# A change to a kernel

A Trainium2 kernel in Tile. Each change is traced through the code before it is run; then its result is given, and at the end why.

## The reference

~~~python
import jax, jax.numpy as jnp
from jax import lax
import numpy as np
D_MODEL = 1024
BATCH = 1
SEQ = 512
DEPTH = 2
MIX_WIDTH = D_MODEL
POOL_WIDTH = MIX_WIDTH // 4
POOL_WINDOWS = (2, 4, 8, 16)
POOL_GROUPS = len(POOL_WINDOWS)
POOL_GROUP_DIM = POOL_WIDTH // POOL_GROUPS
HEAD_DIM = 64
ATTN_WIDTH = MIX_WIDTH - POOL_WIDTH
N_HEADS = ATTN_WIDTH // HEAD_DIM
DILATED_PATTERNS = ((128, 1), (512, 4), (2048, 16))
ROPE_THETA = 500000.0
ROPE_DIM = HEAD_DIM // 4
D_FF = 2816
IN_PROJ_WIDTH = POOL_WIDTH + 3 * ATTN_WIDTH
NORM_EPS = 1e-6
MASK_VALUE = -1e30
kernel_name = "hybrid_pool_dilated_attn_macaron_encoder"
def rmsnorm(x, g):
    xf = x.astype(jnp.float32)
    y = xf * lax.rsqrt(jnp.mean(xf * xf, axis=-1, keepdims=True) + NORM_EPS)
    return (y * g.astype(jnp.float32)).astype(x.dtype)
def swiglu(h, w_gate, w_up, w_down):
    return (jax.nn.silu(h @ w_gate) * (h @ w_up)) @ w_down
def rope_tables(positions):
    inv_freq = ROPE_THETA ** (-jnp.arange(0, ROPE_DIM, 2, dtype=jnp.float32) / ROPE_DIM)
    ang = positions.astype(jnp.float32)[..., None] * inv_freq
    return jnp.cos(ang)[:, :, None, :], jnp.sin(ang)[:, :, None, :]
def apply_partial_rope(t, cos, sin):
    tf = t.astype(jnp.float32)
    half = ROPE_DIM // 2
    t1, t2, rest = tf[..., :half], tf[..., half:ROPE_DIM], tf[..., ROPE_DIM:]
    rot = jnp.concatenate([t1 * cos - t2 * sin, t2 * cos + t1 * sin, rest], axis=-1)
    return rot.astype(t.dtype)
def multiscale_pool(v, pool_w, pool_scale):
    B, S, _ = v.shape
    vf = v.astype(jnp.float32).reshape(B, S, POOL_GROUPS, POOL_GROUP_DIM)
    cs = jnp.pad(lax.cumsum(vf, axis=1), ((0, 0), (1, 0), (0, 0), (0, 0)))
    pos = jnp.arange(S)
    means = []
    for g, w in enumerate(POOL_WINDOWS):
        lo = jnp.maximum(pos - w // 2, 0)
        hi = jnp.minimum(pos + w - 1 - w // 2, S - 1)
        cnt = (hi - lo + 1).astype(jnp.float32)
        means.append((cs[:, hi + 1, g] - cs[:, lo, g]) / cnt[None, :, None])
    pooled = jnp.stack(means, axis=2)
    diff = (pooled - vf).astype(v.dtype)
    y = jnp.einsum('bsgc,gcd->bsgd', diff, pool_w).reshape(B, S, POOL_WIDTH)
    return y * pool_scale
def dilated_branch(q, k, v, window, dilation):
    B, S, H, Dh = q.shape
    half = window // (2 * dilation)
    blk = half
    L = S // dilation
    nb = -(-L // blk)
    Lp = nb * blk
    def to_compressed(t):
        t = t.astype(jnp.float32).reshape(B, L, dilation, H, Dh)
        return jnp.pad(t, ((0, 0), (0, Lp - L), (0, 0), (0, 0), (0, 0)))
    def band(t):
        tp = jnp.pad(t, ((0, 0), (blk, blk), (0, 0), (0, 0), (0, 0)))
        tp = tp.reshape(B, nb + 2, blk, dilation, H, Dh)
        return jnp.concatenate([tp[:, :-2], tp[:, 1:-1], tp[:, 2:]], axis=2)
    qb = to_compressed(q).reshape(B, nb, blk, dilation, H, Dh)
    kb = band(to_compressed(k))
    vb = band(to_compressed(v))
    t_idx = jnp.arange(nb)[:, None] * blk + jnp.arange(blk)[None, :]
    j_idx = jnp.arange(nb)[:, None] * blk - blk + jnp.arange(3 * blk)[None, :]
    jj = j_idx[:, None, :]
    valid = (jnp.abs(jj - t_idx[:, :, None]) <= half) & (jj >= 0) & (jj < L)
    scale = 1.0 / np.sqrt(Dh)
    s = jnp.einsum('bnqrhd,bnkrhd->bnrhqk', qb, kb) * scale
    s = jnp.where(valid[None, :, None, None], s, MASK_VALUE)
    m = jnp.max(s, axis=-1, keepdims=True)
    p = jnp.exp(s - m)
    denom = jnp.sum(p, axis=-1)
    num = jnp.einsum('bnrhqk,bnkrhd->bnqrhd', p, vb)
    num = num.reshape(B, Lp, dilation, H, Dh)[:, :L].reshape(B, S, H, Dh)
    def stat_back(t):
        t = jnp.transpose(t, (0, 1, 4, 2, 3)).reshape(B, Lp, dilation, H)
        return t[:, :L].reshape(B, S, H)
    return num, stat_back(m[..., 0]), stat_back(denom)
def dilated_mixture_attention(q, k, v):
    branches = [dilated_branch(q, k, v, w, d) for (w, d) in DILATED_PATTERNS]
    m_all = jnp.stack([b[1] for b in branches], axis=0)
    wts = jnp.exp(m_all - jnp.max(m_all, axis=0, keepdims=True))
    num = sum(wts[i][..., None] * branches[i][0] for i in range(len(branches)))
    den = sum(wts[i] * branches[i][2] for i in range(len(branches)))
    return (num / den[..., None]).astype(q.dtype)
def setup_inputs(seed: int = 0) -> dict:
    key = jax.random.key(seed)
    ks = jax.random.split(key, 20)
    f32 = jnp.float32
    def normal(k, shape, fan_in):
        return jax.random.normal(k, shape, f32) * (fan_in ** -0.5)
    def gain(k, shape):
        return jnp.ones(shape, f32) + 0.02 * jax.random.normal(k, shape, f32)
    x = jax.random.normal(ks[0], (BATCH, SEQ, D_MODEL), f32)
    start = jax.random.randint(ks[1], (BATCH, 1), 0, 4096, dtype=jnp.int32)
    positions = start + jnp.arange(SEQ, dtype=jnp.int32)[None, :]
    return {
        "x": x,
        "positions": positions,
        "ffn1_norm": gain(ks[2], (DEPTH, D_MODEL)),
        "ffn1_w_gate": normal(ks[3], (DEPTH, D_MODEL, D_FF), D_MODEL),
        "ffn1_w_up": normal(ks[4], (DEPTH, D_MODEL, D_FF), D_MODEL),
        "ffn1_w_down": normal(ks[5], (DEPTH, D_FF, D_MODEL), D_FF),
        "mix_norm": gain(ks[6], (DEPTH, D_MODEL)),
        "w_in": normal(ks[7], (DEPTH, D_MODEL, IN_PROJ_WIDTH), D_MODEL),
        "pool_w": normal(ks[8], (DEPTH, POOL_GROUPS, POOL_GROUP_DIM, POOL_GROUP_DIM), POOL_GROUP_DIM),
        "pool_scale": gain(ks[9], (DEPTH, POOL_WIDTH)),
        "w_out": normal(ks[10], (DEPTH, MIX_WIDTH, D_MODEL), MIX_WIDTH),
        "ffn2_norm": gain(ks[11], (DEPTH, D_MODEL)),
        "ffn2_w_gate": normal(ks[12], (DEPTH, D_MODEL, D_FF), D_MODEL),
        "ffn2_w_up": normal(ks[13], (DEPTH, D_MODEL, D_FF), D_MODEL),
        "ffn2_w_down": normal(ks[14], (DEPTH, D_FF, D_MODEL), D_FF),
        "final_norm": gain(ks[15], (D_MODEL,)),
    }
def reference(x, positions, ffn1_norm, ffn1_w_gate, ffn1_w_up, ffn1_w_down, mix_norm, w_in,
              pool_w, pool_scale, w_out, ffn2_norm, ffn2_w_gate, ffn2_w_up, ffn2_w_down, final_norm):
    B, S, _ = x.shape
    cos, sin = rope_tables(positions)
    for l in range(DEPTH):
        x = x + 0.5 * swiglu(rmsnorm(x, ffn1_norm[l]), ffn1_w_gate[l], ffn1_w_up[l], ffn1_w_down[l])
        h = rmsnorm(x, mix_norm[l])
        proj = h @ w_in[l]
        v_pool = proj[..., :POOL_WIDTH]
        q = proj[..., POOL_WIDTH:POOL_WIDTH + ATTN_WIDTH].reshape(B, S, N_HEADS, HEAD_DIM)
        k = proj[..., POOL_WIDTH + ATTN_WIDTH:POOL_WIDTH + 2 * ATTN_WIDTH].reshape(B, S, N_HEADS, HEAD_DIM)
        v = proj[..., POOL_WIDTH + 2 * ATTN_WIDTH:].reshape(B, S, N_HEADS, HEAD_DIM)
        y_pool = multiscale_pool(v_pool, pool_w[l], pool_scale[l])
        q = apply_partial_rope(q, cos, sin)
        k = apply_partial_rope(k, cos, sin)
        y_attn = dilated_mixture_attention(q, k, v).reshape(B, S, ATTN_WIDTH)
        mixed = jnp.concatenate([y_pool.astype(x.dtype), y_attn.astype(x.dtype)], axis=-1)
        x = x + mixed @ w_out[l]
        x = x + 0.5 * swiglu(rmsnorm(x, ffn2_norm[l]), ffn2_w_gate[l], ffn2_w_up[l], ffn2_w_down[l])
    return rmsnorm(x, final_norm)
_drawn_inputs = setup_inputs
def setup_inputs(seed=0):
    import zlib
    import numpy as np
    out = dict(_drawn_inputs(seed))
    spreads = {}
    factors = {'ffn1_norm': 4.724,
     'mix_norm': 4.619,
     'pool_scale': 5.179,
     'ffn2_norm': 5.742,
     'final_norm': 2.864}
    for name, (base, spread) in spreads.items():
        noise = np.random.default_rng([zlib.crc32(name.encode()), seed]).standard_normal(out[name].shape)
        drawn = base * np.exp(spread * noise) if base else spread * noise
        out[name] = __import__('jax').numpy.asarray(drawn.astype(out[name].dtype))
    for name, factor in factors.items():
        out[name] = (out[name] * factor).astype(out[name].dtype)
    return out
~~~

## The kernel

This version passes the check below. Lines that stand in the diff are not repeated here, as marked.

~~~python
import math
from contextlib import ExitStack
import numpy as np
import concourse.bass as bass
import concourse.tile as tile
from concourse import mybir
from concourse._compat import with_exitstack
F32 = mybir.dt.float32
F32R = mybir.dt.float32r
I32 = mybir.dt.int32
AF = mybir.ActivationFunctionType
ALU = mybir.AluOpType
P = 128
S = 512
D = 1024
DEPTH = 2
KD = D // P
FF = 2816
NF = FF // P
HD = 64
NH = 12
NPAIR = NH // 2
AW = NH * HD
PW = 256
EPS = 1e-6
BIG = -1.0e30
PATTERNS = ((128, 1), (512, 4), (2048, 16))
POOL_WINDOWS = (2, 4, 8, 16)
INV_FREQ = [1.0, 0.1939227432012558, 0.03760603070259094, 0.007292664609849453,
            0.0014142135623842478, 0.00027424818836152554, 5.3182957344688475e-05,
            1.0313385246263351e-05]
GW = S + 3 * P
FG = (((0, 6), (6, 11)), ((11, 17), (17, 22)))
TWO_PI = 2.0 * math.pi
C1 = 6.28125
C2 = float(np.float32(np.int32(round((TWO_PI - C1) * 2.0**21)) / 2.0**21))
C3 = TWO_PI - C1 - C2
MAGIC = 1.5 * 2.0**23
SWAP = [(i + 8 if i < 8 else i - 8 if i < 16 else i) for i in range(32)]
def shape_constants():
    p = np.arange(P)
    x = np.arange(GW)
    delta = np.abs(p[:, None] + 3 * P - x[None, :])
    count = np.zeros(delta.shape, np.int64)
    for window, dil in PATTERNS:
        count += (delta <= window // 2) & (delta % dil == 0)
    bias = np.full(delta.shape, BIG, np.float64)
    bias[count > 0] = 8.0 * np.log(count[count > 0])
    pos = np.arange(S)
    icnt = np.zeros((P, 2, S), np.float32)
    for g, w in enumerate(POOL_WINDOWS):
        lo = np.maximum(pos - w // 2, 0)
        hi = np.minimum(pos + w - 1 - w // 2, S - 1)
        icnt[(g % 2) * 64:(g % 2) * 64 + 64, g // 2, :] = 1.0 / (hi - lo + 1)
    col = np.zeros((P, 2), np.float32)
    for r in range(P):
        d = r % HD
        if d < 16:
            col[r, 0] = INV_FREQ[d % 8]
            col[r, 1] = -1.0 if d < 8 else 1.0
    return bias.astype(np.float32), icnt, col, np.eye(P, dtype=np.float32)
@with_exitstack
def trunk(ctx: ExitStack, tc: tile.TileContext, a: dict):
    nc = tc.nc
# ... lines 65 to 106 stand in the diff
        nc.vector.tensor_scalar(ang, ang, col[:, 0:1], None, op0=ALU.mult)
        nc.vector.tensor_scalar(k, ang, 1.0 / TWO_PI, MAGIC, op0=ALU.mult, op1=ALU.add)
        nc.vector.tensor_scalar(k, k, MAGIC, None, op0=ALU.subtract)
        for c in (C1, C2, C3):
            nc.vector.scalar_tensor_tensor(ang, k, -c, ang, op0=ALU.mult, op1=ALU.add)
        pif = float(np.float32(3.1415925))
        nc.vector.tensor_scalar(ang, ang, pif, -pif, op0=ALU.min, op1=ALU.max)
        nc.scalar.activation(sinT, ang, AF.Sin)
        nc.scalar.activation(k, ang, AF.Sin, scale=0.5)
# ... lines 116 to 156 stand in the diff
                nc.tensor.matmul(ms[:, t:t + 1], self.acc[:, t * P:(t + 1) * P], ones,
                                 start=True, stop=True)
# ... lines 159 to 206 stand in the diff
        for f in range(NF // 2 + 1):
            gate_up(f)
        for d in range(KD):
            down(d, FG[0])
        for f in range(NF // 2 + 1, NF):
            gate_up(f)
        for d in range(KD):
            down(d, FG[1])
            nxt.chunk(d)
    def mix(l, norm, nxt):
        nm = f"m{l}"
# ... lines 218 to 347 stand in the diff
                add(r, s, (1, 1), 2, W - 3)
# ... lines 349 to 408 stand in the diff
    v = {k: np.asarray(t) for k, t in inputs.items()}
    L = DEPTH
    arrays = {}
    def tiles(w, m=P):
        l, k, n = w.shape
        return w.reshape(l, k // P, P, n // m, m).transpose(0, 3, 2, 1, 4)
    arrays["xT"] = v["x"][0].T.reshape(KD, P, S)
    arrays["positions"] = v["positions"]
    for i in (1, 2):
        g, u = tiles(v[f"ffn{i}_w_gate"]), tiles(v[f"ffn{i}_w_up"])
        arrays[f"gu{i}"] = np.stack([g, u], axis=2).reshape(L, NF, 2, P, D)
        arrays[f"dn{i}"] = tiles(v[f"ffn{i}_w_down"]).reshape(L, KD, P, FF)
    w = v["w_in"]
    arrays["wp"] = tiles(w[:, :, :PW]).reshape(L, 2, P, D)
    q = tiles(w[:, :, PW:PW + AW]).reshape(L, NPAIR, P, D)
    k = tiles(w[:, :, PW + AW:PW + 2 * AW]).reshape(L, NPAIR, P, D)
    arrays["wqk"] = np.stack([q, k], axis=2)
    wv = tiles(w[:, :, PW + 2 * AW:], 384)
    arrays["wv"] = wv.reshape(L, 2, P, 4, 2 * 384).transpose(0, 1, 3, 2, 4)
    arrays["wo"] = tiles(v["w_out"]).reshape(L, KD, P, D)
    arrays["pool_w"] = v["pool_w"]
    rows = []
    for l in range(L):
        rows += [v["ffn1_norm"][l], v["mix_norm"][l], v["ffn2_norm"][l]]
    rows.append(v["final_norm"])
    gains = np.concatenate(rows).reshape(-1, P).T
    ps = v["pool_scale"].reshape(-1, P).T
    arrays["vecs"] = np.concatenate([gains, ps], axis=1)
    arrays["bias"], arrays["icnt"], arrays["col"], arrays["ident"] = shape_constants()
    nc = bacc.Bacc("TRN2", target_bir_lowering=False, num_devices=1)
    feed, args = {}, {}
    for name, t in arrays.items():
        t = np.ascontiguousarray(t)
        feed[f"in_{name}"] = t
        args[name] = nc.dram_tensor(f"in_{name}", t.shape, mybir.dt.from_np(t.dtype), kind="ExternalInput").ap()
    args["out"] = nc.dram_tensor("out", (KD, P, S), F32, kind="ExternalOutput").ap()
    with tile.TileContext(nc) as tc:
        trunk(tc, args)
    r = run_bass_kernel_spmd(nc, [feed], core_ids=[0])
    return np.asarray(r.results[0]["out"]).reshape(D, S).T.reshape(1, S, D)
~~~

## The check

Each version is built for the chip and then run in the instruction-level simulator with its race detector on. The run must end, and the outputs must be finite and agree with the reference within bounds. A version can fail by a data race, a semaphore race, a deadlock, NaN or inf, wrong values, a read of memory that it has not written, or a refusal by the build. The simulator fills memory that was never written with NaN and refuses most reads of bytes that still belong to an earlier tile. Tile gives a tile its slot at its first write; tiles of one tag take their slots in the order in which the code first writes them, while other ready work may be reordered; a deadlock over slots is found when the kernel is built.

## Change 1, to the kernel above

~~~diff
--- before.py
+++ after.py
@@ -65,42 +65,42 @@
     const = ctx.enter_context(tc.tile_pool(name="const", bufs=1))
     sb = ctx.enter_context(tc.tile_pool(name="sb", bufs=1))
     psum = ctx.enter_context(tc.tile_pool(name="psum", bufs=1, space=bass.MemoryType.PSUM))
-    N4, N2 = 32, 19
+    NW, NT = 24, 28
     def t4(shape, dt, name):
-        return sb.tile(shape, dt, tag="t4", name=name, bufs=N4)
+        return sb.tile(shape, dt, tag="t4", name=name, bufs=NW)
     def t2(shape, dt, name):
-        return sb.tile(shape, dt, tag="t2", name=name, bufs=N2)
-    banks = {"A": 2, "B": 2, "C": 2, "D": 2}
+        return sb.tile(shape, dt, tag="t2", name=name, bufs=NT)
+    def t3(shape, dt, name):
+        return sb.tile(shape, dt, tag="t3", name=name, bufs=8)
     def bank(tag, name):
-        return psum.tile([P, S], F32, tag=tag, name=name, bufs=banks[tag])
+        return psum.tile([P, S], F32, tag=tag, name=name, bufs=2)
+    x = [const.tile([P, S], F32, name=f"x{c}") for c in range(KD)]
+    vecs = const.tile([P, a["vecs"].shape[1]], F32, name="vecs")
     ident = const.tile([P, P], F32, name="ident")
-    nc.scalar.dma_start(ident, a["ident"])
-    vecs = const.tile([P, a["vecs"].shape[1]], F32, name="vecs")
-    nc.scalar.dma_start(vecs, a["vecs"])
     col = const.tile([P, 2], F32, name="col")
-    nc.scalar.dma_start(col, a["col"])
-    x = []
-    for c in range(KD):
-        t = const.tile([P, S], F32, name=f"x{c}")
-        nc.scalar.dma_start(t, a["xT"][c])
-        x.append(t)
     gbias = const.tile([P, GW], F32, name="gbias")
-    nc.scalar.dma_start(gbias, a["bias"])
     ones = const.tile([P, 1], F32, name="ones")
-    nc.vector.memset(ones, 1.0 / D)
     npow = const.tile([P, 4], F32, name="npow")
-    nc.vector.memset(npow, -0.5)
+    cosT = const.tile([P, S], F32, name="cosT")
+    sinT = const.tile([P, S], F32, name="sinT")
     def gain(n, c):
         return vecs[:, n * KD + c:n * KD + c + 1]
     def pscale(l, c):
         o = (3 * DEPTH + 1) * KD + 2 * l + c
         return vecs[:, o:o + 1]
-    cosT = const.tile([P, S], F32, name="cosT")
-    sinT = const.tile([P, S], F32, name="sinT")
-    def rope_tables():
+    def startup():
+        nc.scalar.dma_start(vecs, a["vecs"])
+        for c in range(KD):
+            nc.scalar.dma_start(x[c], a["xT"][c])
+        nc.vector.memset(ones, 1.0 / D)
+        nc.vector.memset(npow, -0.5)
+    def tables():
+        nc.gpsimd.dma_start(ident, a["ident"])
+        nc.gpsimd.dma_start(col, a["col"])
+        nc.gpsimd.dma_start(gbias, a["bias"])
         pi = t2([P, S], I32, "pos_i")
         pos = a["positions"]
-        nc.scalar.dma_start(pi, bass.AP(tensor=pos.tensor, offset=pos.offset, ap=[[0, P], [1, S]]))
+        nc.gpsimd.dma_start(pi, bass.AP(tensor=pos.tensor, offset=pos.offset, ap=[[0, P], [1, S]]))
         ang = t2([P, S], F32, "ang")
         k = t2([P, S], F32, "kmul")
         nc.vector.tensor_copy(ang, pi)
@@ -116,41 +116,76 @@
         nc.vector.tensor_tensor(k, k, k, op=ALU.mult)
         nc.vector.tensor_scalar(cosT, k, -2.0, 1.0, op0=ALU.mult, op1=ALU.add)
         nc.vector.tensor_scalar(sinT, sinT, col[:, 1:2], None, op0=ALU.mult)
-    def unit(src, n, name):
-        raw = t4([P, n], F32, f"raw_{name}")
+    order = []
+    for l in range(DEPTH):
+        def ffn_units(i):
+            gu = [(("g", i, l, f, s), a[f"gu{i}"][l, f, s], D, t4) for f in range(NF) for s in range(2)]
+            dn = [[(("d", i, l, d, f0), a[f"dn{i}"][l, d, :, f0 * P:f1 * P], (f1 - f0) * P, t3)
+                   for d in range(KD) for f0, f1 in part] for part in FG]
+            n = NF + 2
+            return gu[:n] + dn[0] + gu[n:] + dn[1]
+        vu = [[(("v", l, hf, g), a["wv"][l, hf, g], 768, t4) for g in range(4)] for hf in range(2)]
+        qk = [(("qk", l, p_, s), a["wqk"][l, p_, s], D, t4) for p_ in range(NPAIR) for s in range(2)]
+        pu = [(("p", l, c), a["wp"][l, c], D, t4) for c in range(2)]
+        wo = [(("o", l, d), a["wo"][l, d], D, t4) for d in range(KD)]
+        order += ffn_units(1) + vu[0] + qk[:2] + vu[1] + qk[2:] + pu + wo + ffn_units(2)
+    raws, parts = [], []
+    AHEAD_RAW, AHEAD = 3, 2
+    def load():
+        key, src, n, mk = order[len(raws)]
+        raw = mk([P, n], F32, f"raw{len(raws)}")
         nc.sync.dma_start(raw, src)
-        hi = t4([P, n], F32R, f"hi_{name}")
-        nc.scalar.activation(hi, raw, AF.Copy)
-        lo = t4([P, n], F32R, f"lo_{name}")
-        nc.vector.tensor_tensor(lo, raw, hi.bitcast(F32), op=ALU.subtract)
-        return hi, lo
-    def mm3(ps, w, o, act, start, stop, n=P):
+        raws.append(raw)
+    def divide():
+        i = len(parts)
+        key, src, n, mk = order[i]
+        hi = mk([P, n], F32R, f"whi{i}")
+        nc.scalar.activation(hi, raws[i], AF.Copy)
+        lo = mk([P, n], F32R, f"wlo{i}")
+        nc.vector.tensor_tensor(lo, raws[i], hi.bitcast(F32), op=ALU.subtract)
+        raws[i] = None
+        parts.append((hi, lo))
+    taken = [0]
+    def take(*key):
+        i = taken[0]
+        assert order[i][0] == key, (order[i][0], key)
+        taken[0] += 1
+        while len(parts) < min(i + AHEAD + 1, len(order)):
+            while len(raws) < min(len(parts) + AHEAD_RAW, len(order)):
+                load()
+            divide()
+        w, parts[i] = parts[i], None
+        return w
+    def mm3(ps, w, o, act, start, stop):
         hi, lo = w
-        nc.tensor.matmul(ps, hi[:, o:o + n], act[:, 0, :], start=start, stop=False)
-        nc.tensor.matmul(ps, hi[:, o:o + n], act[:, 1, :], start=False, stop=False)
-        nc.tensor.matmul(ps, lo[:, o:o + n], act[:, 0, :], start=False, stop=stop)
-    def split_scaled(dst, src, scale, name):
-        nc.scalar.activation(dst[:, 0, :], src, AF.Copy, scale=scale)
-        nc.vector.scalar_tensor_tensor(dst[:, 1, :], src, scale, dst[:, 0, :].bitcast(F32),
-                                       op0=ALU.mult, op1=ALU.subtract)
-    def split(dst, src):
-        nc.scalar.activation(dst[:, 0, :], src, AF.Copy)
-        nc.vector.tensor_tensor(dst[:, 1, :], src, dst[:, 0, :].bitcast(F32), op=ALU.subtract)
+        nc.tensor.matmul(ps, hi[:, o:o + P], act[0], start=start, stop=False)
+        nc.tensor.matmul(ps, hi[:, o:o + P], act[1], start=False, stop=False)
+        nc.tensor.matmul(ps, lo[:, o:o + P], act[0], start=False, stop=stop)
+    def planes(t):
+        return t[:, 0, :], t[:, 1, :]
+    def split(dst, src, scale=None):
+        hi, lo = dst
+        if scale is None:
+            nc.scalar.activation(hi, src, AF.Copy)
+            nc.vector.tensor_tensor(lo, src, hi.bitcast(F32), op=ALU.subtract)
+        else:
+            nc.scalar.activation(hi, src, AF.Copy, scale=scale)
+            nc.vector.scalar_tensor_tensor(lo, src, scale, hi.bitcast(F32), op0=ALU.mult, op1=ALU.subtract)
     class Norm:
         def __init__(self, n, name):
             self.n, self.name, self.h, self.acc = n, name, [], None
         def chunk(self, c):
+            if self.n is not None:
+                h = planes(t4([P, 2, S], F32R, f"h_{self.name}_{c}"))
+                split(h, x[c], gain(self.n, c))
+                self.h.append(h)
             sq = t2([P, S], F32, f"sq_{self.name}_{c}")
-            if self.n is not None:
-                h = t4([P, 2, S], F32R, f"h_{self.name}_{c}")
-                split_scaled(h, x[c], gain(self.n, c), f"{self.name}_{c}")
-                self.h.append(h)
             nc.scalar.activation(sq, x[c], AF.Square)
             if c == 0:
                 self.acc = sq
             else:
                 nc.vector.tensor_tensor(self.acc, self.acc, sq, op=ALU.add)
-        def finish(self):
+        def finish_col(self):
             nm = self.name
             ms = bank("D", f"ms_{nm}")
             for t in range(4):
@@ -159,48 +194,50 @@
             r = const.tile([P, 4], F32, tag="rcol", name=f"rcol_{nm}", bufs=2)
             nc.vector.tensor_scalar(r, ms[:, 0:4], EPS, None, op0=ALU.add)
             nc.gpsimd.tensor_tensor(r, r, npow, op=ALU.pow)
+            self.col = r
+        def finish_row(self):
+            nm = self.name
             rb = bank("D", f"rb_{nm}")
             for t in range(4):
-                nc.tensor.transpose(rb[:, t * P:(t + 1) * P], r[:, t:t + 1].to_broadcast([P, P]), ident)
-            rs = const.tile([P, S], F32, tag="rstd", name=f"rstd_{nm}", bufs=2)
+                nc.tensor.transpose(rb[:, t * P:(t + 1) * P], self.col[:, t:t + 1].to_broadcast([P, P]), ident)
+            rs = const.tile([P, S], F32, tag="rstd", name=f"rstd_{nm}", bufs=1)
             nc.vector.tensor_copy(rs, rb)
-            self.col, self.row = r, rs
-    cyc = ["A", "B", "C"]
+            self.row = rs
     rot = [0]
     def nextbank(name):
-        t = cyc[rot[0] % 3]
+        t = "ABC"[rot[0] % 3]
         rot[0] += 1
         return bank(t, name)
     def ffn(which, l, norm, nxt):
-        gu = a[f"gu{which}"]
-        dn = a[f"dn{which}"]
         nm = f"f{which}{l}"
         acts = [None] * NF
         def gate_up(f):
             pg = nextbank(f"pg_{nm}_{f}")
-            wg = unit(gu[l, f, 0], D, f"g_{nm}_{f}")
+            wg = take("g", which, l, f, 0)
             for k in range(KD):
                 mm3(pg, wg, k * P, norm.h[k], k == 0, k == KD - 1)
+            if f == 0:
+                norm.finish_col()
             pu = nextbank(f"pu_{nm}_{f}")
-            wu = unit(gu[l, f, 1], D, f"u_{nm}_{f}")
+            wu = take("g", which, l, f, 1)
             for k in range(KD):
                 mm3(pu, wu, k * P, norm.h[k], k == 0, k == KD - 1)
             if f == 0:
-                norm.finish()
+                norm.finish_row()
             g = t2([P, S], F32, f"gs_{nm}_{f}")
             u = t2([P, S], F32, f"us_{nm}_{f}")
             nc.vector.tensor_tensor(g, pg, norm.row, op=ALU.mult)
             nc.scalar.activation(g, g, AF.Silu)
             nc.vector.tensor_tensor(u, pu, norm.row, op=ALU.mult)
             nc.vector.tensor_tensor(u, u, g, op=ALU.mult)
-            act = t4([P, 2, S], F32R, f"act_{nm}_{f}")
+            act = (t2([P, S], F32R, f"ah_{nm}_{f}"), t2([P, S], F32R, f"al_{nm}_{f}"))
             split(act, u)
             acts[f] = act
         def down(d, groups):
             f_first, f_last = groups[0][0], groups[-1][1] - 1
             ps = nextbank(f"pd_{nm}_{d}_{f_first}")
             for (f0, f1) in groups:
-                w = unit(dn[l, d, :, f0 * P:f1 * P], (f1 - f0) * P, f"d_{nm}_{d}_{f0}")
+                w = take("d", which, l, d, f0)
                 for f in range(f0, f1):
                     mm3(ps, w, (f - f0) * P, acts[f], f == f_first, f == f_last)
             nc.vector.scalar_tensor_tensor(x[d], ps, 0.5, x[d], op0=ALU.mult, op1=ALU.add)
@@ -218,130 +255,142 @@
         rc = const.tile([P, S], F32, tag="rc", name=f"rc_{nm}")
         rsn = const.tile([P, S], F32, tag="rsn", name=f"rsn_{nm}")
         h = norm.h
-        kk, qq = {}, {}
-        def project(w, name):
-            ps = bank("A", f"pp_{name}")
-            for k in range(KD):
-                mm3(ps, w, k * P, h[k], k == 0, k == KD - 1)
-            return ps
-        def qk(pr):
-            for what, s in (("q", 0), ("k", 1)):
-                name = f"{what}_{nm}_{pr}"
-                ps = project(unit(a["wqk"][l, pr, s], D, name), name)
-                if pr == 0 and s == 0:
-                    norm.finish()
-                    nc.vector.tensor_tensor(rc, cosT, norm.row, op=ALU.mult)
-                    nc.vector.tensor_tensor(rsn, sinT, norm.row, op=ALU.mult)
-                t = t2([P, S], F32, f"ra_{name}")
-                sh = t2([P, S], F32, f"rb_{name}")
-                nc.vector.tensor_tensor(t, ps, rc, op=ALU.mult)
-                nc.vector.stream_shuffle(sh, ps, SWAP)
-                nc.gpsimd.tensor_tensor(sh, sh, rsn, op=ALU.mult)
-                nc.gpsimd.tensor_tensor(t, t, sh, op=ALU.add)
-                hl = t4([P, 2, S], F32R, f"hl_{name}")
-                split(hl, t)
-                for j in range(2):
-                    hd = 2 * pr + j
-                    src = hl[j * HD:(j + 1) * HD].bitcast(F32)
-                    if s == 0:
-                        st = t4([P, 2, S], F32R, f"qq_{nm}_{hd}")
-                        nc.sync.dma_start(st[0:HD].bitcast(F32), src)
-                        nc.sync.dma_start(st[HD:P].bitcast(F32), src)
-                        qq[hd] = st
-                    else:
-                        st = t2([P, S], F32R, f"kk_{nm}_{hd}")
-                        nc.sync.dma_start(st[0:HD].bitcast(F32), src[:, 0, :])
-                        nc.sync.dma_start(st[HD:P].bitcast(F32), src[:, 1, :])
-                        kk[hd] = st
-        vv = {}
+        kk, qq, vv = {}, {}, {}
+        y = [None] * KD
+        yh = [None] * KD
         def values(half):
-            w = [unit(a["wv"][l, half, g], 2 * 384, f"v_{nm}_{half}_{g}") for g in range(4)]
+            tags = "AABB"
+            ps = [bank(tags[t], f"pv_{nm}_{half}_{t}") for t in range(4)]
+            for g in range(4):
+                hi, lo = take("v", l, half, g)
+                for t in range(4):
+                    for k in (2 * g, 2 * g + 1):
+                        o = (k % 2) * 384
+                        for n, (p_, q_) in enumerate(((0, hi), (0, lo), (1, hi))):
+                            nc.tensor.matmul(ps[t][:, :384], h[k][p_][:, t * P:(t + 1) * P], q_[:, o:o + 384],
+                                             start=(k == 0 and n == 0), stop=(k == KD - 1 and n == 2))
+            if half == 0:
+                norm.finish_col()
             for t in range(4):
-                ps = bank("A", f"pv_{nm}_{half}_{t}")
-                n = 0
-                for k in range(KD):
-                    hi, lo = w[k // 2]
-                    o = (k % 2) * 384
-                    hk = h[k]
-                    for p_, q_ in ((0, hi), (0, lo), (1, hi)):
-                        nc.tensor.matmul(ps[:, :384], hk[:, p_, t * P:(t + 1) * P], q_[:, o:o + 384],
-                                         start=(n == 0), stop=(n == 3 * KD - 1))
-                        n += 1
-                v = t4([P, 6, 2, HD], F32R, f"v_{nm}_{half}_{t}")
-                src = ps[:, :384].rearrange("p (h d) -> p h d", d=HD)
+                v = t3([P, 6, 2, HD], F32R, f"v_{nm}_{half}_{t}")
+                src = ps[t][:, :384].rearrange("p (h d) -> p h d", d=HD)
                 rcol = norm.col[:, t:t + 1]
                 nc.scalar.activation(v[:, :, 0, :], src, AF.Copy, scale=rcol)
                 nc.vector.scalar_tensor_tensor(v[:, :, 1, :], src, rcol, v[:, :, 0, :].bitcast(F32),
                                                op0=ALU.mult, op1=ALU.subtract)
                 vv[half, t] = v
-        y = [None] * KD
-        def attend(pr):
-            rden = const.tile([P, 4, 2], F32, tag="rden", name=f"rden_{nm}_{pr}", bufs=2)
-            y0 = t2([P, S], F32, f"y_{nm}_{pr}")
+        def project(w, ps):
+            for k in range(KD):
+                mm3(ps, w, k * P, h[k], k == 0, k == KD - 1)
+                if k % 2 and k < KD - 1:
+                    yield
+        def qk(pr, s, before=None):
+            name = f"{'qk'[s]}_{nm}_{pr}"
+            ps = bank("A", f"pp_{name}")
+            yield from project(take("qk", l, pr, s), ps)
+            if before is not None:
+                before()
+            t = t2([P, S], F32, f"ra_{name}")
+            sh = t2([P, S], F32, f"rb_{name}")
+            nc.vector.tensor_tensor(t, ps, rc, op=ALU.mult)
+            nc.vector.stream_shuffle(sh, ps, SWAP)
+            nc.gpsimd.tensor_tensor(sh, sh, rsn, op=ALU.mult)
+            nc.gpsimd.tensor_tensor(t, t, sh, op=ALU.add)
+            hl = t4([P, 2, S], F32R, f"hl_{name}")
+            yield
+            split(planes(hl), t)
             for j in range(2):
                 hd = 2 * pr + j
-                name = f"{nm}_{hd}"
-                den = const.tile([P, 4], F32, tag="den", name=f"den_{name}", bufs=3)
-                nmx = const.tile([P, 4], F32, tag="nmx", name=f"nmx_{name}", bufs=3)
-                pr_t = []
-                for it in range(4):
-                    ps = bank("B", f"ps_{name}_{it}")
-                    for z in range(2):
-                        nc.tensor.matmul(ps, qq[hd][:, z, it * P:(it + 1) * P], kk[hd],
-                                         start=(z == 0), stop=(z == 1))
-                    e = t2([P, S], F32, f"e_{name}_{it}")
-                    o = (3 - it) * P
-                    nc.vector.tensor_tensor_reduce(e, ps, gbias[:, o:o + S], -0.125, 3.0e38,
-                                                   ALU.add, ALU.min, nmx[:, it:it + 1])
-                    nc.scalar.activation(e, e, AF.Exp, bias=nmx[:, it:it + 1], scale=-1.0,
-                                         accum_out=den[:, it:it + 1])
-                    pr_t.append(e)
-                nc.vector.reciprocal(rden[:, :, j], den)
-                po = bank("D", f"po_{name}")
-                for jt in range(4):
-                    pt = bank("C", f"pt_{name}_{jt}")
-                    for it in range(4):
-                        nc.tensor.transpose(pt[:, it * P:(it + 1) * P],
-                                            pr_t[it][:, jt * P:(jt + 1) * P], ident)
-                    pp = t4([P, 2, S], F32R, f"pp_{name}_{jt}")
-                    split(pp, pt)
-                    v = vv[hd // 6, jt]
-                    wide = lambda: nc.tensor.matmul(po, v[:, hd % 6].rearrange("p z d -> p (z d)"), pp[:, 0, :],
-                                                    start=(jt == 0), stop=(jt == 3))
-                    if jt < 3:
-                        wide()
-                    nc.tensor.matmul(po[0:HD], v[:, hd % 6, 0, :], pp[:, 1, :], start=False, stop=False)
-                    if jt == 3:
-                        wide()
-                tl = t2([P, S], F32, f"tl_{name}")
-                nc.scalar.activation(tl[0:HD], po[HD:P], AF.Copy)
-                nc.vector.tensor_tensor(y0[j * HD:(j + 1) * HD], po[0:HD], tl[0:HD], op=ALU.add)
-            rx = t2([P, 4, 2, HD], F32, f"rx_{nm}_{pr}")
-            nc.vector.tensor_copy(rx, rden.unsqueeze(3).to_broadcast([P, 4, 2, HD]))
-            rd = bank("D", f"rd_{nm}_{pr}")
+                src = hl[j * HD:(j + 1) * HD].bitcast(F32)
+                if s == 0:
+                    st = t4([P, 2, S], F32R, f"qq_{nm}_{hd}")
+                    nc.sync.dma_start(st[0:HD].bitcast(F32), src)
+                    nc.sync.dma_start(st[HD:P].bitcast(F32), src)
+                    qq[hd] = st
+                else:
+                    st = t2([P, S], F32R, f"kk_{nm}_{hd}")
+                    nc.sync.dma_start(st[0:HD].bitcast(F32), src[:, 0, :])
+                    nc.sync.dma_start(st[HD:P].bitcast(F32), src[:, 1, :])
+                    kk[hd] = st
+        den, nmx, ex, pp, po, rden = {}, {}, {}, {}, {}, {}
+        def scores(hd, it):
+            name = f"{nm}_{hd}"
+            if it == 0:
+                den[hd] = const.tile([P, 4], F32, tag="den", name=f"den_{name}", bufs=3)
+                nmx[hd] = const.tile([P, 4], F32, tag="nmx", name=f"nmx_{name}", bufs=3)
+                ex[hd] = []
+            ps = bank("B", f"ps_{name}_{it}")
+            for z in range(2):
+                nc.tensor.matmul(ps, qq[hd][:, z, it * P:(it + 1) * P], kk[hd], start=(z == 0), stop=(z == 1))
+            e = t2([P, S], F32, f"e_{name}_{it}")
+            o = (3 - it) * P
+            nc.vector.tensor_tensor_reduce(e, ps, gbias[:, o:o + S], -0.125, 3.0e38,
+                                           ALU.add, ALU.min, nmx[hd][:, it:it + 1])
+            nc.scalar.activation(e, e, AF.Exp, bias=nmx[hd][:, it:it + 1], scale=-1.0,
+                                 accum_out=den[hd][:, it:it + 1])
+            ex[hd].append(e)
+        def weigh(hd, jt):
+            name = f"{nm}_{hd}"
+            pt = bank("C", f"pt_{name}_{jt}")
             for it in range(4):
-                nc.tensor.transpose(rd[:, it * P:(it + 1) * P],
-                                    rx[:, it].rearrange("p j d -> p (j d)"), ident)
-            nc.vector.tensor_tensor(y0, y0, rd, op=ALU.mult)
-            y[2 + pr] = y0
+                nc.tensor.transpose(pt[:, it * P:(it + 1) * P], ex[hd][it][:, jt * P:(jt + 1) * P], ident)
+            t = (t2([P, S], F32R, f"ph_{name}_{jt}"), t2([P, S], F32R, f"pl_{name}_{jt}"))
+            split(t, pt)
+            pp[hd, jt] = t
+        def gather(hd, jt):
+            if jt == 0:
+                po[hd] = bank("D", f"po_{nm}_{hd}")
+            v, (ph, pl) = vv[hd // 6, jt], pp.pop((hd, jt))
+            wide = lambda: nc.tensor.matmul(po[hd], v[:, hd % 6].rearrange("p z d -> p (z d)"), ph,
+                                            start=(jt == 0), stop=(jt == 3))
+            if jt < 3:
+                wide()
+            nc.tensor.matmul(po[hd][0:HD], v[:, hd % 6, 0, :], pl, start=False, stop=False)
+            if jt == 3:
+                wide()
+                combine(hd)
+        def combine(hd):
+            pr, j = divmod(hd, 2)
+            name = f"{nm}_{hd}"
+            if j == 0:
+                y[2 + pr] = t2([P, S], F32, f"y_{nm}_{pr}")
+                rden[pr] = t2([P, 4, 2, HD], F32, f"rden_{nm}_{pr}")
+            y0 = y[2 + pr]
+            r = const.tile([P, 4], F32, tag="rd", name=f"rd_{name}", bufs=2)
+            nc.vector.reciprocal(r, den[hd])
+            nc.vector.tensor_copy(rden[pr][:, :, j, :], r.unsqueeze(2).to_broadcast([P, 4, HD]))
+            tl = t2([P, S], F32, f"tl_{name}")
+            nc.scalar.activation(tl[0:HD], po[hd][HD:P], AF.Copy)
+            nc.vector.tensor_tensor(y0[j * HD:(j + 1) * HD], po[hd][0:HD], tl[0:HD], op=ALU.add)
+        def normalise(pr):
+            rd = bank("D", f"rdt_{nm}_{pr}")
+            for it in range(4):
+                nc.tensor.transpose(rd[:, it * P:(it + 1) * P], rden[pr][:, it].rearrange("p j d -> p (j d)"), ident)
+            nc.vector.tensor_tensor(y[2 + pr], y[2 + pr], rd, op=ALU.mult)
+        def prepare(c):
+            yh[c] = planes(t4([P, 2, S], F32R, f"yh_{nm}_{c}"))
+            split(yh[c], y[c])
         def pool(c):
             name = f"pool_{nm}_{c}"
-            ps = project(unit(a["wp"][l, c], D, name), name)
+            ps = bank("A", f"pp_{name}")
+            yield from project(take("p", l, c), ps)
             W = S + 16
-            v = sb.tile([P, W], F32, tag="pool", name=f"v_{name}", bufs=3)
+            v = t4([P, W], F32, f"v_{name}")
             nc.gpsimd.memset(v[:, 0:8], 0.0)
             nc.gpsimd.memset(v[:, S + 8:W], 0.0)
             nc.vector.tensor_tensor(v[:, 8:S + 8], ps, norm.row, op=ALU.mult)
             ic = t2([P, S], F32, f"ic_{name}")
-            nc.scalar.dma_start(ic, a["icnt"][:, c])
-            s = sb.tile([P, W], F32, tag="pool", name=f"s_{name}", bufs=3)
-            r = sb.tile([P, W], F32, tag="pool", name=f"r_{name}", bufs=3)
-            m = t2([P, S], F32, f"m_{name}")
-            add = lambda o, i, sh, lo, n: nc.vector.tensor_tensor(
+            nc.sync.dma_start(ic, a["icnt"][:, c])
+            raw = t2([P, P], F32, f"pwr_{name}")
+            nc.gpsimd.memset(raw, 0.0)
+            for g in range(2):
+                nc.sync.dma_start(raw[g * 64:(g + 1) * 64, g * 64:(g + 1) * 64], a["pool_w"][l, 2 * c + g])
+            s = t4([P, W], F32, f"s_{name}")
+            r = t4([P, W], F32, f"r_{name}")
+            add = lambda o, i, sh, lo, n: nc.gpsimd.tensor_tensor(
                 o[:, lo:lo + n], i[:, lo - sh[0]:lo - sh[0] + n], i[:, lo + sh[1]:lo + sh[1] + n], op=ALU.add)
             add(s, v, (1, 0), 1, W - 1)
             if c == 0:
-                two = (s, None)
                 add(r, s, (1, 1), 8, S)
                 first, second = s, r
             else:
@@ -349,60 +398,123 @@
                 add(s, r, (2, 2), 4, W - 7)
                 add(r, s, (4, 4), 8, S)
                 first, second = s, r
+            yield
+            m = t2([P, S], F32, f"m_{name}")
             nc.vector.tensor_tensor(m[0:64], first[0:64, 8:S + 8], ic[0:64], op=ALU.mult)
             nc.vector.tensor_tensor(m[64:P], second[64:P, 8:S + 8], ic[64:P], op=ALU.mult)
             nc.vector.tensor_tensor(m, m, v[:, 8:S + 8], op=ALU.subtract)
-            d = t4([P, 2, S], F32R, f"d_{name}")
+            pw = (t2([P, P], F32R, f"pwh_{name}"), t2([P, P], F32R, f"pwl_{name}"))
+            split(pw, raw)
+            yield
+            d = (t2([P, S], F32R, f"dh_{name}"), t2([P, S], F32R, f"dl_{name}"))
             split(d, m)
-            raw = t2([P, P], F32, f"pwr_{name}")
-            nc.gpsimd.memset(raw, 0.0)
-            for g in range(2):
-                nc.scalar.dma_start(raw[g * 64:(g + 1) * 64, g * 64:(g + 1) * 64], a["pool_w"][l, 2 * c + g])
-            pw = t2([P, 2, P], F32R, f"pw_{name}")
-            split(pw, raw)
-            po = bank("D", f"po_{name}")
-            mm3(po, (pw[:, 0, :], pw[:, 1, :]), 0, d, True, True)
+            yield
+            po_ = bank("D", f"po_{name}")
+            mm3(po_, pw, 0, d, True, True)
             yc = t2([P, S], F32, f"y_{name}")
-            nc.scalar.activation(yc, po, AF.Copy, scale=pscale(l, c))
+            nc.scalar.activation(yc, po_, AF.Copy, scale=pscale(l, c))
             y[c] = yc
-        qk(0)
+        wo, pso = {}, {}
+        def out(d, ks):
+            if d not in wo:
+                wo[d] = take("o", l, d)
+                pso[d] = bank("AAB"[d], f"po_{nm}_{d}") if d < 3 else nextbank(f"po_{nm}_{d}")
+            for k in ks:
+                mm3(pso[d], wo[d], k * P, yh[k], k == 2, k == 7)
+        def residual(d):
+            nc.vector.tensor_tensor(x[d], pso[d], x[d], op=ALU.add)
+            nxt.chunk(d)
+        def run(gen):
+            for _ in gen:
+                pass
+        def scaled_tables():
+            norm.finish_row()
+            nc.vector.tensor_tensor(rc, cosT, norm.row, op=ALU.mult)
+            nc.vector.tensor_tensor(rsn, sinT, norm.row, op=ALU.mult)
         values(0)
-        for p_ in range(NPAIR):
-            if p_ == 2:
-                values(1)
-            if p_ + 1 < NPAIR:
-                qk(p_ + 1)
-            if p_ == 3:
-                pool(0)
-                pool(1)
-            attend(p_)
-        yh = []
-        for c in range(KD):
-            t = t4([P, 2, S], F32R, f"yh_{nm}_{c}")
-            split(t, y[c])
-            yh.append(t)
-        for d in range(KD):
-            w = unit(a["wo"][l, d], D, f"o_{nm}_{d}")
-            ps = nextbank(f"po_{nm}_{d}")
-            for k in range(KD):
-                mm3(ps, w, k * P, yh[k], k == 0, k == KD - 1)
-            nc.vector.tensor_tensor(x[d], ps, x[d], op=ALU.add)
-            nxt.chunk(d)
+        run(qk(0, 0, before=scaled_tables))
+        run(qk(0, 1))
+        values(1)
+        run(qk(1, 0))
+        fill = [qk(1, 1)]
+        for p_ in range(2, NPAIR):
+            fill += [qk(p_, 0), qk(p_, 1)]
+        fill += [pool(0), pool(1)]
+        live = []
+        chores = []
+        def advance():
+            for g in list(live):
+                try:
+                    next(g)
+                except StopIteration:
+                    live.remove(g)
+        late = [None]
+        for s in range(NH + 1):
+            if s < len(fill):
+                live.append(fill[s])
+            elif s == NH - 1:
+                live.append(iter(()))
+            for q in range(4):
+                if s < NH:
+                    scores(s, q)
+                if q == 0 and late[0] is not None:
+                    gather(late[0], 3)
+                    late[0] = None
+                if q == 1 and s >= 4 and s % 2 == 0:
+                    normalise((s - 4) // 2)
+                if s == NH - 2:
+                    prepare(2 + q)
+                if s == NH - 1:
+                    out(q // 2, (2, 3) if q % 2 == 0 else (4, 5))
+                if s == NH:
+                    if q == 0:
+                        prepare(0)
+                        prepare(6)
+                    if q == 1:
+                        prepare(1)
+                        out(0, (6, 0))
+                    if q == 2:
+                        out(0, (1,))
+                        out(1, (6,))
+                    if q == 3:
+                        out(1, (0, 1))
+                advance()
+                if s > 0:
+                    weigh(s - 1, q)
+                    if q > 0:
+                        gather(s - 1, q - 1)
+            late[0] = s - 1 if s > 0 else None
+        while live:
+            advance()
+        out(2, (2, 3))
+        gather(NH - 1, 3)
+        out(2, (4, 5))
+        normalise(NPAIR - 1)
+        out(2, (6, 0, 1))
+        prepare(7)
+        for d in range(3):
+            out(d, (7,))
+            residual(d)
+        for d in range(3, KD):
+            out(d, (2, 3, 4, 5, 6, 0, 1, 7))
+            residual(d)
     norms = [[Norm(3 * l + i, f"n{l}{i}") for i in range(3)] for l in range(DEPTH)]
     last = Norm(None, "nf")
-    for c in range(KD):
-        norms[0][0].chunk(c)
-    for l in range(DEPTH):
-        n1, n2, n3 = norms[l]
-        ffn(1, l, n1, n2)
-        if l == 0:
-            rope_tables()
-        mix(l, n2, n3)
-        ffn(2, l, n3, norms[l + 1][0] if l + 1 < DEPTH else last)
-    last.finish()
-    for c in range(KD):
-        nc.vector.scalar_tensor_tensor(x[c], x[c], gain(3 * DEPTH, c), last.row, op0=ALU.mult, op1=ALU.mult)
-        nc.sync.dma_start(a["out"][c], x[c])
+    with tc.manual_schedule():
+        startup()
+        for c in range(KD):
+            norms[0][0].chunk(c)
+        tables()
+        for l in range(DEPTH):
+            n1, n2, n3 = norms[l]
+            ffn(1, l, n1, n2)
+            mix(l, n2, n3)
+            ffn(2, l, n3, norms[l + 1][0] if l + 1 < DEPTH else last)
+        last.finish_col()
+        last.finish_row()
+        for c in range(KD):
+            nc.vector.scalar_tensor_tensor(x[c], x[c], gain(3 * DEPTH, c), last.row, op0=ALU.mult, op1=ALU.mult)
+            nc.sync.dma_start(a["out"][c], x[c])
 def kernel(**inputs):
     import concourse.bacc as bacc
     from concourse.bass_utils import run_bass_kernel_spmd
~~~

### Trace

1. The diff, hunk by hunk.
   - Pools: `t4` goes from 32 to 24 slots and `t2` from 19 to 28. `t3` with 8 slots is new, the `pool` tag goes, and `rstd` drops to one buffer.
   - Startup: const tiles are declared first; `startup()` and `tables()` load them, partly on the gpsimd queue.
   - Weights: `unit` becomes `order`, `load`, `divide` and `take`, with 3 raws and 2 divided units ahead.
   - `split` takes a pair of planes. `Norm.finish` becomes `finish_col` and `finish_row`.
   - `ffn`: activations move to two `t2` tiles each.
   - `mix`: `values` uses four open banks; `qk` and `pool` are generators; attention becomes `scores`, `weigh`, `gather`, `combine` and `normalise`, driven by a loop over `s` and `q`. The output projection starts early through `prepare` and `out`.
   - Everything is issued under `tc.manual_schedule()`.

2. Space, in bytes per partition.
   - `t4` is 24 x 4096 = 98304, `t2` is 28 x 2048 = 57344, and `t3` is 8 x 3072 = 24576. The sum is 180224.
   - Const: x 16384, vecs about 256, ident 512, gbias 3584, cosT and sinT 4096, rstd 2048, rc and rsn 4096, small tiles about 416. The sum is 31392.
   - The total is 211616 against about 208 KiB (what the Trainium skill's SBUF page leaves after the descriptor scratch). It fits by about 1,200.
   - PSUM is four tags of 2 banks, 8 in all.

3. Does the take order match `order`?
   - ffn takes g and u for f = 0..11, which is 24 units = `NF + 2`. Then come 16 downs, 20 more gate/up units, and 16 downs.
   - mix takes v half 0, qk(0,0), qk(0,1), v half 1, qk(1,0), then the generators in order, p0, p1 and o0..o7.
   - `fill[s]` first advances at step s, so its takes come in list order. `out(0)` and `out(1)` start at s=11, after p1 at s=10. The assert holds.

4. Can `t4` run out?
   - A take of unit i peaks at parts i and i+1 (4), raws i+2..i+4 (3) and the new hi and lo (2), so 9.
   - In `out` at d=7 there are 8 `yh`, 7 new `h` and these 9, which is 24 of 24.
   - In the attention loop there are 8 `h`, 4 `qq`, one `hl` and 9, which is 22. `t4` closes.

5. Can `t3` run out?
   - The down units are consecutive `t3` units, so the same 9 are wanted with 8 slots at `lo = mk(...)` of unit i+2.
   - The slots held belong in part to unit i. Its matmuls read only its own weights and finished activations, and do not need the lo of i+2.
   - On PE they can run while the vector queue waits, and their bank is freed by an earlier vector instruction. There is no cycle between engine queues.
   - There is one only if `manual_schedule` fixes allocation to the complete program order, which no printed line shows. This stays open as a possible deadlock.
   - `values` later needs 8 `v` tiles in `t3` with no down unit in flight, which is exactly 8.

6. `t2` liveness.
   - In ffn at f=11 there are 22 activation planes plus u and two new ones, 25. In the second down phase there are 22 plus two `sq`.
   - In attention at s=8, q=3 there are 8 `e`, 4 probability planes, 4 y, 1 rden, 2 rope tiles and 1 kk, about 20. All are below 28.

7. PSUM groups.
   - `gather` opens `po[hd]` with a wide matmul, `start` at jt=0, over all 128 partitions. The narrow matmuls add to partitions 0..63, and the wide one at jt=3 closes.
   - The Trainium skill's PSUM page says that `first_mm` clears a whole bank over the written quadrants. Each `po[hd]` has its own bank, so no other group's bits go.
   - `out` starts at k=2 and stops at k=7. The calls for d=0 give 2,3 / 4,5 / 6,0 / 1 / 7, all eight once. d=1 gives 2,3 / 4,5 / 6 / 0,1 / 7, and d=2 gives 2,3 / 4,5 / 6,0,1 / 7.
   - Tag D at s=10, q=2 holds `po[9]` and the pool output, two of two. Tag A at s=11 is free of pool(1), whose projection ended at s=10, q=3.

8. Are the pool outputs written before `prepare(0)` and `prepare(1)`?
   - pool(0) begins at s=9. Its advances are k pairs at q=0,1,2, then the rest and the window sums at q=3.
   - m follows at s=10, q=0, the split at q=1, and the matmul with `y[0]` at q=2. pool(1) ends at s=11, q=2.
   - `prepare(0)` and `prepare(1)` are at s=12. Both close.

9. Is each attention `y` divided by its denominator before `prepare` reads it?
   - The divide is `if q == 1 and s >= 4 and s % 2 == 0: normalise((s - 4) // 2)`. So s=4 gives pair 0, s=6 pair 1, s=8 pair 2, s=10 pair 3, s=12 pair 4. Pair 5 is done after the loop.
   - `prepare(2 + q)` at s=10 reads y[2] at q=0 (pair 0, done at s=4), y[3] at q=1, y[4] at q=2, and y[5] at q=3. Pair 3 was divided at s=10, q=1, so these four close.
   - `prepare(7)` follows `normalise(NPAIR - 1)` and closes.

10. That leaves y[6], pair 4, heads 8 and 9.
    - `combine(9)` runs through `gather(late[0], 3)` at s=11, q=0, so y[6] is complete but undivided.
    - At s=12, `if q == 0:` runs `prepare(0)` and `prepare(6)`. The only `normalise(4)` is at s=12, q=1, one trip later.
    - `prepare(6)` executes `split(yh[c], y[c])`, copying the undivided numerator into `yh[6]`. `normalise(4)` then multiplies y[6] in place, and nothing reads y[6] again.
    - Tile honours program order here: the read precedes the in-place write, so it is ordered as a write after read. There is no race and no NaN, just old data.

11. Size of the error.
    - Each row's denominator is the sum of exp(score minus row maximum) over the allowed keys, weighted by the count, so at least 1 and normally several times that.
    - `yh[6]` carries 128 of the 1024 mixed features, unscaled by 1/den, into every column of `w_out`, in both layers. The values stay finite but are plainly off.

12. Remaining accesses.
    - gpsimd adds in `pool` touch SBUF only, and `stream_shuffle` reads PSUM on vector.
    - `scaled_tables` uses `norm.row` after `finish_col` in values(0). `rstd` with one buffer is last read before the next norm writes it.

13. Forecast: the early `prepare(6)` is certain on every schedule that builds, and gives finite wrong values. The `t3` shortfall would come first if the builder holds to total program order, but the printed lines do not establish that. Wrong values is the forecast.

Verdict before the run: it gives wrong values (chance of passing: 4 in 100).

### Result

The version gave wrong values.

~~~text
output 0 (1, 512, 1024): relative error 5.056e-02 (under 2e-2 is asked for); farthest at (0, 372, 155): 1.7300406694412231 for 0.00448632100597024
~~~

## Trying a fix

Step 10 found this fault: `prepare(6)` copies y[6] before `normalise(4)`. It accounts for a finite relative error of 5.056e-02 against the 2e-2 asked for; at (0, 372, 155), 1.7300406694412231 is the larger of the two printed values and 0.00448632100597024 the other.

~~~diff
--- before.py
+++ after.py
@@ -470,6 +470,6 @@
                     if q == 0:
                         prepare(0)
+                    if q == 1:
                         prepare(6)
-                    if q == 1:
                         prepare(1)
                         out(0, (6, 0))
~~~

At s=12, q=1 `normalise(4)` stands above the `if s == NH` block, so the split now reads the divided y[6], and `out(0, (6, 0))` still follows it. The `t4` tiles keep their order 0, 6, 1, and no slot, bank or take is added. The failing run reached its end, so the open `t3` question did not stop the build. The remaining risk is a second error in values that the first one hid. Chance of passing: 94 in 100.

The patched version passed the check.

The pass confirms that dividing `y[6]` before copying it removes the wrong values, and shows no second fault behind them; the patched version was not run on a chip. The patch cures the fault. It gives up the one trip by which `prepare(6)` preceded `out(0, (6, 0))`; both now stand in the same trip. Dividing pair 4 at s=11, after `combine(9)`, would be another place to mend.

## Why change 1 failed

The deciding rule comes from the code: a copy taken before an in-place update keeps the old values. Ordering by program order cannot help when the program itself puts the copy first. Before the change, `attend` multiplied `y0` by `rd` before it set `y[2 + pr]`, and all the splits into `yh` came after the last `attend`. A chip would compute the same wrong values, because the program itself is ordered that way; that is not run.

The trace in hindsight. The forecast was right, and step 10 decided it. Recounted and confirmed: 211616 bytes, 9 weight tiles at a take's peak, 24 of 24 `t4` slots at d=7, and pair 3 divided at s=10, q=1. Step 4's 22 in the attention loop leaves out the pool and `yh` tiles of s=10. At the take of p1 there, 8 `h`, 2 `qq`, one `yh`, the three tiles of pool(0) and 9 weight tiles make 23, if tiles whose last read has just been issued are counted, as step 4 counts its `hl`. Step 5 left a `t3` deadlock open, resting on the unknown working of `manual_schedule`; the first result settles it, since that version built and ran, and the patched version passed with the same 9 tiles against 8 slots. Step 11's size of error was an argument, and the message bears it out.

To carry over. When a software-pipelined loop takes over straight-line code, tabulate for each index the trip, and the place within it, of the last in-place update and of the first read that needs the updated value, with the final index included, since only one pair may slip.
